# A hybrid attention and convolution mixer between two gated feed-forward blocks

A Trainium2 kernel in Tile, and a series of changes to it. Each change is traced through the code, then its result is given.

The kernel cuts every weight matrix into blocks of 256 rows and at most 512 columns and walks one list of them. The sync queue loads `raw` five blocks ahead, ScalarE and VectorE split it into float32r parts two blocks ahead, and TensorE adds three products per row tile and k step into two `acc` PSUM tiles. When a group's last block is multiplied, its `done` function reads the `acc` tiles; transposes, the convolution and the attention heads run as delayed calls and as generators that advance one step per block. All SBUF tiles come from pool `sb` and all PSUM tiles from `ps`, where four `wk` and four `acc` slots fill the eight banks. The framework derives every semaphore from the tile accesses, and tiles of one name share their slots.

## The inputs

The reference program's inputs, by name, type and shape:

~~~text
x: float32 [1, 256, 2048]
ffn1_norm: float32 [1, 2048]
ffn1_w1: float32 [1, 2048, 5632]
ffn1_w3: float32 [1, 2048, 5632]
ffn1_w2: float32 [1, 5632, 2048]
mix_norm: float32 [1, 2048]
w_in: float32 [1, 2048, 13568]
conv_w: float32 [1, 3, 1, 512]
attn_sinks: float32 [1, 8]
w_branch: float32 [1, 4, 512, 2048]
w_out: float32 [1, 2048, 2048]
ffn2_norm: float32 [1, 2048]
ffn2_w1: float32 [1, 2048, 5632]
ffn2_w3: float32 [1, 2048, 5632]
ffn2_w2: float32 [1, 5632, 2048]
final_norm: float32 [2048]
~~~

## The kernel

This version passes the check below.

~~~python
from contextlib import ExitStack
import concourse.bass as bass
import concourse.tile as tile
from concourse import mybir
from concourse.masks import make_identity
from concourse._compat import with_exitstack
F32 = mybir.dt.float32
F32R = mybir.dt.float32r
AF = mybir.ActivationFunctionType
OP = mybir.AluOpType
AX = mybir.AxisListType
P = 128
D = 2048
S = 256
NT = S // P
DFF = 5632
NK = D // P
NF = DFF // P
NQ = 512
KB = 2
LA = 2
HD = 64
WARM = 10
EPS = 1e-6
BIG = 1e30
QSCALE = HD ** -0.5
QA, KA, VA, QB, KBR, VB, QC = (i * 512 for i in range(7))
KC = 3584
BG, CG, HH = 3840, 4352, 4864
GATE = 5376
@with_exitstack
def hybrid_mixer_kernel(
    ctx: ExitStack,
    tc: tile.TileContext,
    x: bass.AP,
    ffn1_norm: bass.AP,
    ffn1_w1: bass.AP,
    ffn1_w3: bass.AP,
    ffn1_w2: bass.AP,
    mix_norm: bass.AP,
    w_in: bass.AP,
    conv_w: bass.AP,
    attn_sinks: bass.AP,
    w_branch: bass.AP,
    w_out: bass.AP,
    ffn2_norm: bass.AP,
    ffn2_w1: bass.AP,
    ffn2_w3: bass.AP,
    ffn2_w2: bass.AP,
    final_norm: bass.AP,
    out: bass.AP,
):
    nc = tc.nc
    sb = ctx.enter_context(tc.tile_pool(name="sb", bufs=1))
    ps = ctx.enter_context(tc.tile_pool(name="ps", bufs=4, space=bass.MemoryType.PSUM))
    ctx.enter_context(tc.manual_schedule())
    ident = sb.tile([P, P], F32, name="ident")
    make_identity(nc, ident)
    gain = sb.tile([NK, P], F32, name="gain")
    nc.sync.dma_start(gain, ffn1_norm[0].rearrange("(k p) -> k p", p=P))
    vecs = sb.tile([44, P], F32, name="vecs")
    sinks = sb.tile([P, 8], F32, name="sinks")
    vt = sb.tile([P, 60], F32, name="vt")
    gains = [vt[:, i * NK:(i + 1) * NK] for i in range(3)]
    taps = vt[:, 48:60]
    xr = {(t, c): sb.tile([P, NQ], F32, name=f"x{t}_{c}") for c in range(4) for t in range(NT)}
    def load_vectors():
        for i, g in enumerate((mix_norm, ffn2_norm)):
            nc.scalar.dma_start(vecs[i * NK:(i + 1) * NK, :], g[0].rearrange("(k p) -> k p", p=P))
        nc.scalar.dma_start(vecs[32:44, :], conv_w[0, :, 0, :].rearrange("j (k p) -> (j k) p", p=P))
        nc.scalar.dma_start(sinks, bass.AP(tensor=attn_sinks.tensor, offset=attn_sinks.offset,
                                           ap=[[0, P], [1, 8]]))
    def columns(dst, src, n):
        tp = ps.tile([P, NQ], F32, name="wk")
        nc.tensor.transpose(tp[:, :n], src, ident[:n, :n])
        nc.vector.tensor_copy(dst, tp[:, :n])
    dist_a = sb.tile([P, 384], F32, name="dist_a")
    dist_c = sb.tile([P, 384], F32, name="dist_c")
    strict = sb.tile([P, P], F32, name="strict")
    uneg = sb.tile([P, P], F32, name="uneg")
    nones = sb.tile([P, P], F32, name="nones")
    mhalf = sb.tile([P, 2], F32, name="mhalf")
    def constants():
        nc.gpsimd.memset(mhalf, -0.5)
        nc.gpsimd.iota(dist_a[:, :P], pattern=[[-1, P]], base=0, channel_multiplier=1,
                       allow_small_or_imprecise_dtypes=True)
        nc.gpsimd.iota(dist_a[:, P:], pattern=[[-1, S]], base=P, channel_multiplier=1,
                       allow_small_or_imprecise_dtypes=True)
        for lo, n, b in ((0, P, 0), (P, S, P)):
            nc.gpsimd.affine_select(out=dist_a[:, lo:lo + n], in_=dist_a[:, lo:lo + n],
                                    pattern=[[-1, n]], compare_op=OP.is_ge, fill=BIG, base=b,
                                    channel_multiplier=1)
        nc.gpsimd.tensor_copy(dist_c, dist_a)
        nc.gpsimd.affine_select(out=dist_c[:, P:2 * P], in_=dist_a[:, P:2 * P], pattern=[[1, P]],
                                compare_op=OP.is_gt, fill=BIG, base=0, channel_multiplier=-1)
        nc.gpsimd.memset(nones, -1.0)
        nc.gpsimd.memset(strict, 1.0)
        nc.gpsimd.affine_select(out=strict, in_=strict, pattern=[[1, P]], compare_op=OP.is_gt,
                                fill=0.0, base=0, channel_multiplier=-1)
        nc.gpsimd.affine_select(out=uneg, in_=nones, pattern=[[-1, P]], compare_op=OP.is_gt,
                                fill=0.0, base=0, channel_multiplier=1)
    blocks = []
    after = {}
    chains = []
    posts = {}
    class Group:
        def __init__(self, w, row0, nk, col0, n, stat, done):
            self.n, self.nk, self.stat, self.done = n, nk, stat, done
            self.ps = None
            for k0 in range(0, nk, KB):
                ap = w[row0 + k0 * P:row0 + (k0 + KB) * P, col0:col0 + n]
                blocks.append([self, k0, ap.rearrange("(k p) n -> p k n", p=P), None, None])
    raws = {}
    def load(i):
        if i < 8 and i % 2 == 0:
            for t in range(NT):
                c = i // 2
                nc.sync.dma_start(xr[t, c], x[0, t * P:(t + 1) * P, c * NQ:(c + 1) * NQ])
        if i < len(blocks):
            g, k0, ap = blocks[i][:3]
            raws[i] = sb.tile([P, KB, NQ], F32, name="raw", bufs=6)
            if i == 0:
                for k in range(KB):
                    nc.sync.dma_start(raws[i][:, k, :g.n], ap[:, k])
            else:
                nc.sync.dma_start(raws[i][:, :, :g.n], ap)
    def split(i):
        if i < len(blocks):
            n = blocks[i][0].n
            raw = raws.pop(i)[:, :, :n]
            left = len(blocks) - i
            if LA < left <= n_last:
                hi = [sb.tile([P, NT, S], F32R, name="xhi", bufs=8) for _ in range(KB)]
                lo = [sb.tile([P, NT, S], F32R, name="xlo", bufs=8) for _ in range(KB)]
                hi = [h.rearrange("p t s -> p (t s)") for h in hi]
                lo = [h.rearrange("p t s -> p (t s)") for h in lo]
                pieces = [(h, l, raw[:, k]) for k, (h, l) in enumerate(zip(hi, lo))]
            else:
                hi = sb.tile([P, KB, NQ], F32R, name="whi", bufs=LA + 1)[:, :, :n]
                lo = sb.tile([P, KB, NQ], F32R, name="wlo", bufs=LA + 1)[:, :, :n]
                pieces = [(hi, lo, raw)]
                if i == 0:
                    pieces = [(hi[:, k], lo[:, k], raw[:, k]) for k in range(KB)]
                hi, lo = ([a[:, k] for k in range(KB)] for a in (hi, lo))
            for h, l, r in pieces:
                nc.scalar.copy(h, r)
                nc.vector.tensor_sub(l, r, h.bitcast(F32))
            blocks[i][3:] = [hi, lo]
    def multiply(i, tiles=range(NT)):
        g, k0, _, hi, lo = blocks[i]
        if g.ps is None:
            g.ps = [ps.tile([P, NQ], F32, name="acc") for _ in range(NT)]
        for k in range(k0, k0 + KB):
            for t in tiles:
                sh, sl = g.stat(k, t)
                o = g.ps[t][:, :g.n]
                wh, wl = hi[k - k0], lo[k - k0]
                nc.tensor.matmul(o, sl, wh, start=(k == 0), stop=False)
                nc.tensor.matmul(o, sh, wl, start=False, stop=False)
                nc.tensor.matmul(o, sh, wh, start=False, stop=(k == g.nk - 1))
        return k0 + KB == g.nk
    now = [0]
    def later(d, f, *a):
        posts.setdefault(now[0] + d, []).append((f, a))
    def run_chains():
        for ch in chains[:2]:
            if ch[1] <= now[0]:
                try:
                    gap = next(ch[0])
                    ch[1] = now[0] + gap
                except StopIteration:
                    chains.remove(ch)
                return
    def split_to(hi, lo, src, scale=None):
        if scale is None:
            nc.scalar.copy(hi, src)
            nc.vector.tensor_sub(lo, src, hi.bitcast(F32))
        else:
            nc.scalar.activation(hi, src, AF.Copy, scale=scale)
            nc.vector.scalar_tensor_tensor(lo, src, scale, hi.bitcast(F32), op0=OP.mult,
                                           op1=OP.subtract)
    class Norm:
        def __init__(self, i):
            self.i = i
            self.ss = sb.tile([P, NT, 4], F32, name=f"ss{i}")
            self.r = sb.tile([P, NT], F32, name=f"rstd{i}")
            self.hi, self.lo = {}, {}
        def squares(self, c, tiles=range(NT)):
            for t in tiles:
                junk = sb.tile([P, NQ], F32, name="junk")
                nc.scalar.activation(junk, xr[t, c], AF.Square, accum_out=self.ss[:, t, c:c + 1])
        def rstd(self, t0=0, t1=NT):
            ts = slice(t0, t1)
            v = sb.tile([P, t1 - t0], F32, name=f"var{self.i}_{t0}")
            nc.vector.tensor_reduce(v, self.ss[:, ts], axis=AX.X, op=OP.add)
            nc.vector.tensor_scalar(v, v, 1.0 / D, EPS, op0=OP.mult, op1=OP.add)
            r = self.r[:, ts]
            nc.gpsimd.tensor_tensor(r, v, mhalf[:, ts], op=OP.pow)
            e = sb.tile([P, t1 - t0], F32, name=f"err{self.i}_{t0}")
            nc.vector.tensor_mul(e, r, r)
            nc.vector.tensor_mul(e, e, v)
            nc.vector.tensor_scalar(e, e, -0.5, 1.5, op0=OP.mult, op1=OP.add)
            nc.vector.tensor_mul(r, r, e)
        def transposed(self, c, halves=(0, 1)):
            for j in halves:
                tp = ps.tile([P, 2, S], F32, name="wk")
                for k in range(2):
                    for t in range(NT):
                        o = (2 * j + k) * P
                        nc.tensor.transpose(tp[:, k, t * P:(t + 1) * P], xr[t, c][:, o:o + P], ident)
                hi = sb.tile([P, 2, S], F32R, name="xhi", bufs=8)
                lo = sb.tile([P, 2, S], F32R, name="xlo", bufs=8)
                for k in range(2):
                    kt = 4 * c + 2 * j + k
                    split_to(hi[:, k], lo[:, k], tp[:, k], gains[self.i][:, kt:kt + 1])
                    self.hi[kt], self.lo[kt] = hi[:, k], lo[:, k]
        def stat(self, k, t):
            s = slice(t * P, (t + 1) * P)
            return self.hi[k][:, s], self.lo[k][:, s]
    class Parts:
        def __init__(self):
            self.hi, self.lo = {}, {}
        def chunk(self, c):
            if c not in self.hi:
                self.hi[c] = sb.tile([P, 4, S], F32R, name="hhi", bufs=5)
                self.lo[c] = sb.tile([P, 4, S], F32R, name="hlo", bufs=5)
            return self.hi[c], self.lo[c]
        def fill(self, c, src):
            hi, lo = self.chunk(c)
            for j in range(2):
                tp = ps.tile([P, 2, S], F32, name="wk")
                for k in range(2):
                    for t in range(NT):
                        o = (2 * j + k) * P
                        nc.tensor.transpose(tp[:, k, t * P:(t + 1) * P], src[t][:, o:o + P], ident)
                split_to(hi[:, 2 * j:2 * j + 2], lo[:, 2 * j:2 * j + 2], tp)
        def stat(self, base):
            def f(k, t):
                c, j = divmod(base + k, 4)
                s = slice(t * P, (t + 1) * P)
                return self.hi[c][:, j, s], self.lo[c][:, j, s]
            return f
    def tmp(n=NQ, name="tmp"):
        return sb.tile([P, NQ], F32, name=name, bufs=6)
    def swiglu(norm, w1, w3, w2, finish):
        for part, (c0, c1) in enumerate(((0, 4), (4, 8), (8, 11))):
            h = Parts()
            for c in range(c0, c1):
                act = {}
                def gated(p, act=act):
                    for t in range(NT):
                        sig = tmp()
                        nc.scalar.activation(sig, p[t], AF.Sigmoid, scale=norm.r[:, t:t + 1])
                        act[t] = tmp()
                        nc.vector.scalar_tensor_tensor(act[t], p[t], norm.r[:, t:t + 1], sig,
                                                       op0=OP.mult, op1=OP.mult)
                def product(p, act=act, i=c - c0, h=h):
                    hs = {}
                    for t in range(NT):
                        hs[t] = tmp()
                        nc.vector.scalar_tensor_tensor(hs[t], p[t], norm.r[:, t:t + 1], act[t],
                                                       op0=OP.mult, op1=OP.mult)
                    later(2, h.fill, i, hs)
                Group(w1[0], 0, NK, c * NQ, NQ, norm.stat, gated)
                Group(w3[0], 0, NK, c * NQ, NQ, norm.stat, product)
            for c in range(4):
                def add(p, tiles=range(NT), c=c, part=part):
                    for t in tiles:
                        nc.vector.scalar_tensor_tensor(xr[t, c], p[t], 0.5, xr[t, c], op0=OP.mult,
                                                       op1=OP.add)
                    if part == 2:
                        finish(c, tiles)
                Group(w2[0], c0 * NQ, (c1 - c0) * 4, c * NQ, NQ, h.stat(0), add)
    def next_norm(norm):
        def f(c, tiles):
            norm.squares(c)
            if c == 3:
                norm.rstd()
            later(2, norm.transposed, c)
        return f
    y = {n: Parts() for n in range(4)}
    def y_part(n):
        return y[n].chunk(0)
    def mixer(norm, finish):
        r8 = sb.tile([P, NT], F32, name="r8")
        def proj(scale, dst):
            def f(p):
                for t in range(NT):
                    o = dst(t)
                    nc.scalar.activation(o, p[t][:, :o.shape[-1]], AF.Copy, scale=scale[:, t:t + 1])
            return f
        def tposed(dst, src, blks):
            for j in range(0, blks, 2):
                n = min(2, blks - j)
                tp = ps.tile([P, 2, S], F32, name="wk")
                for k in range(n):
                    for t in range(NT):
                        o = (j + k) * P
                        nc.tensor.transpose(tp[:, k, t * P:(t + 1) * P], src[t][:, o:o + P], ident)
                nc.vector.tensor_copy(dst[:, j:j + n], tp[:, :n])
        def to_heads(col, scale, name, n=NQ):
            box = []
            def f(p):
                st = {}
                for t in range(NT):
                    st[t] = tmp()
                    nc.scalar.activation(st[t], p[t], AF.Copy, scale=scale[:, t:t + 1])
                box.append(sb.tile([P, 4, S], F32, name=name, bufs=2 if name == "q" else 1))
                later(2, tposed, box[0], st, 4)
            Group(w_in[0], 0, NK, col, NQ, norm.stat, f)
            return box
        def values(col, then):
            def f(p):
                dst = sb.tile([P, NT, NQ], F32, name="v")
                for t in range(NT):
                    nc.vector.tensor_scalar_mul(dst[:, t], p[t], norm.r[:, t:t + 1])
                then(dst)
            Group(w_in[0], 0, NK, col, NQ, norm.stat, f)
        def at(*shape):
            return sb.tile([P, *shape], F32, name="at", bufs=5)
        def start(g):
            chains.append([g, now[0] + 2])
        cv = {}
        def conv_in(key):
            def f(p):
                cv[key] = {}
                for t in range(NT):
                    cv[key][t] = tmp()
                    if key != "u":
                        nc.scalar.activation(cv[key][t], p[t], AF.Copy, scale=norm.r[:, t:t + 1])
                    else:
                        nc.vector.scalar_tensor_tensor(cv[key][t], p[t], norm.r[:, t:t + 1],
                                                       cv["c"][t], op0=OP.mult, op1=OP.mult)
                if key == "u":
                    for j in range(2):
                        start(conv(j))
            return f
        def conv(j):
            hi, lo = y_part(3)
            ut = at(2, S + 2)
            nc.vector.memset(ut[:, :, :2], 0.0)
            tp = ps.tile([P, 2, S], F32, name="wk")
            tb = ps.tile([P, 2, S], F32, name="wk")
            for k in range(2):
                for t in range(NT):
                    o = (2 * j + k) * P
                    nc.tensor.transpose(tp[:, k, t * P:(t + 1) * P], cv["u"][t][:, o:o + P], ident)
                    nc.tensor.transpose(tb[:, k, t * P:(t + 1) * P], cv["b"][t][:, o:o + P], ident)
            nc.scalar.copy(ut[:, :, 2:], tp)
            o = at(2, S)
            for k in range(2):
                b = 2 * j + k
                nc.vector.tensor_scalar_mul(o[:, k], ut[:, k, 2:], taps[:, 8 + b:9 + b])
                for i in (1, 0):
                    nc.vector.scalar_tensor_tensor(o[:, k], ut[:, k, i:i + S],
                                                   taps[:, 4 * i + b:4 * i + b + 1], o[:, k],
                                                   op0=OP.mult, op1=OP.add)
            nc.vector.tensor_mul(o, o, tb)
            split_to(hi[:, 2 * j:2 * j + 2], lo[:, 2 * j:2 * j + 2], o)
            yield 1
        def weighted(n, pair, pT, v, heads):
            hi, lo = y_part(n)
            o = ps.tile([P, NQ], F32, name="wk")
            for h in range(2):
                rows, cols = slice(h * HD, (h + 1) * HD), slice(heads[h] * HD, (heads[h] + 1) * HD)
                nc.tensor.matmul(o[rows, :S], v[:, 0, cols], pT[:, h, :S], start=True, stop=False)
                nc.tensor.matmul(o[rows, P:S], v[:, 1, cols], pT[:, h, S:], start=False, stop=True)
            split_to(hi[:, pair], lo[:, pair], o[:, :S])
        def softmax(n, pair, qT, kT, v, dist, slopes, sink, vheads):
            lg = at(2, 384)
            sc = [ps.tile([P, NQ], F32, name="wk") for _ in range(2)]
            for h in range(2):
                q = qT[h * HD:(h + 1) * HD, pair, :]
                k = kT[h * HD:(h + 1) * HD]
                nc.tensor.matmul(sc[h][:, :P], q[:, :P], k[:, :P], start=True, stop=True)
                nc.tensor.matmul(sc[h][:, P:384], q[:, P:], k, start=True, stop=True)
            for h in range(2):
                nc.vector.scalar_tensor_tensor(lg[:, h], dist, -slopes[2 * pair + h],
                                               sc[h][:, :384], op0=OP.mult, op1=OP.add)
            yield 1
            st = sb.tile([P, 4, 2, 2], F32, name="st", bufs=3)
            m, l = st[:, 0], st[:, 1]
            nc.vector.tensor_reduce(m[:, 0], lg[:, :, :P], axis=AX.X, op=OP.max)
            nc.vector.tensor_reduce(m[:, 1], lg[:, :, P:], axis=AX.X, op=OP.max)
            if sink is not None:
                sk = sink[:, None, 2 * pair:2 * pair + 2].to_broadcast([P, 2, 2])
                nc.vector.tensor_max(m, m, sk)
            nc.vector.tensor_scalar_mul(m, m, -1.0)
            if sink is not None:
                nc.vector.tensor_tensor(st[:, 2], m, sk, op=OP.add)
            yield 1
            if sink is not None:
                nc.scalar.activation(st[:, 3], st[:, 2], AF.Exp)
            for h in range(2):
                for t, a, b in ((0, 0, P), (1, P, 384)):
                    nc.scalar.activation(lg[:, h, a:b], lg[:, h, a:b], AF.Exp,
                                         bias=m[:, t, h:h + 1], accum_out=l[:, t, h:h + 1])
            yield 1
            if sink is not None:
                nc.vector.tensor_add(l, l, st[:, 3])
            nc.vector.reciprocal(l, l)
            for h in range(2):
                for t, a, b in ((0, 0, P), (1, P, 384)):
                    nc.vector.tensor_scalar_mul(lg[:, h, a:b], lg[:, h, a:b], l[:, t, h:h + 1])
            yield 1
            pT = at(2, 384)
            for h in range(2):
                tp = ps.tile([P, NQ], F32, name="wk")
                for i in range(3):
                    b = slice(i * P, (i + 1) * P)
                    nc.tensor.transpose(tp[:, b], lg[:, h, b], ident)
                if h:
                    nc.vector.tensor_copy(pT[:, h], tp[:, :384])
                else:
                    nc.scalar.copy(pT[:, h], tp[:, :384])
            yield 1
            weighted(n, pair, pT, v, vheads)
            yield 1
        def sticks(n, pair, qT, kT, v):
            z = [ps.tile([P, NQ], F32, name="wk") for _ in range(2)]
            for h in range(2):
                q = qT[h * HD:(h + 1) * HD, pair, :]
                k = kT[h * HD:(h + 1) * HD]
                nc.tensor.matmul(z[h][:, :S], k[:, :P], q, start=True, stop=True)
                nc.tensor.matmul(z[h][:, S:384], k[:, P:], q[:, P:], start=True, stop=True)
            e = at(2, 384)
            for h in range(2):
                nc.scalar.activation(e[:, h], z[h][:, :384], AF.Abs)
            nc.scalar.activation(e, e, AF.Exp, scale=-1.0)
            yield 1
            nc.scalar.activation(e, e, AF.Ln, bias=1.0)
            yield 1
            def diagonal(a):
                d = a.rearrange("p h (b c) -> p h b c", c=P)[:, :, 0:3:2, :]
                nc.vector.tensor_mul(d, d, strict[:, None, None, :].to_broadcast([P, 2, 2, P]))
            sp = at(2, 384)
            for h in range(2):
                nc.vector.scalar_tensor_tensor(sp[:, h], z[h][:, :384], 0.0, e[:, h], op0=OP.max,
                                               op1=OP.add)
            diagonal(sp)
            yield 1
            ls = at(2, 384)
            for h in range(2):
                nc.vector.scalar_tensor_tensor(ls[:, h], z[h][:, :384], 0.0, e[:, h], op0=OP.min,
                                               op1=OP.subtract)
            yield 1
            af = [ps.tile([P, NQ], F32, name="wk") for _ in range(2)]
            for h in range(2):
                nc.tensor.matmul(af[h][:, :S], uneg, sp[:, h, :S], start=True, stop=False)
                nc.tensor.matmul(af[h][:, P:S], nones, sp[:, h, S:], start=False, stop=True)
                nc.tensor.matmul(af[h][:, S:384], uneg, sp[:, h, S:], start=True, stop=True)
            for h in range(2):
                nc.vector.tensor_add(ls[:, h], ls[:, h], af[h][:, :384])
            yield 1
            nc.scalar.activation(ls, ls, AF.Exp)
            yield 1
            diagonal(ls)
            yield 1
            weighted(n, pair, ls, v, (2 * pair, 2 * pair + 1))
            yield 1
        merged = {}
        mt = Parts()
        order = (3, 2, 0, 1)
        def branches(n):
            for c in range(4):
                g = {}
                def gate(p, g=g):
                    for t in range(NT):
                        g[t] = tmp()
                        nc.scalar.activation(g[t], p[t], AF.Sigmoid, scale=norm.r[:, t:t + 1])
                def branch(p, g=g, n=n, c=c):
                    for t in range(NT):
                        if n == order[0]:
                            merged[t, c] = sb.tile([P, NQ], F32, name=f"merged{t}_{c}")
                            nc.vector.tensor_mul(merged[t, c], g[t], p[t])
                        else:
                            nc.vector.tensor_mul(g[t], g[t], p[t])
                            nc.vector.tensor_add(merged[t, c], merged[t, c], g[t])
                    if n == order[-1]:
                        later(2, mt.fill, c, {t: merged[t, c] for t in range(NT)})
                Group(w_in[0], 0, NK, GATE + n * D + c * NQ, NQ, norm.stat, gate)
                Group(w_branch[0, n], 0, 4, c * NQ, NQ, y[n].stat(0), branch)
        slopes = [2.0 ** (-8.0 * i / 16) for i in range(1, 17)]
        def scaled(p):
            nc.vector.tensor_scalar_mul(r8, norm.r, QSCALE)
            conv_in("b")(p)
        Group(w_in[0], 0, NK, BG, NQ, norm.stat, scaled)
        Group(w_in[0], 0, NK, CG, NQ, norm.stat, conv_in("c"))
        Group(w_in[0], 0, NK, HH, NQ, norm.stat, conv_in("u"))
        qc = to_heads(QC, r8, "q")
        kc = sb.tile([P, 2, S], F32, name="kc")
        vc = sb.tile([P, NT, P], F32, name="vc")
        def kv_c(p):
            st = {}
            for t in range(NT):
                st[t] = tmp()
                d = st[t][:, :S].rearrange("p (h r e) -> p h r e", h=2, r=2)
                src = p[t][:, :P].rearrange("p (h e) -> p h e", h=2)
                for i in range(2):
                    nc.scalar.activation(d[:, :, i], src, AF.Copy, scale=norm.r[:, t:t + 1])
                nc.vector.tensor_scalar_mul(vc[:, t], p[t][:, P:S], norm.r[:, t:t + 1])
            later(2, tposed, kc, st, 2)
            for pair in range(4):
                chains.append([softmax(2, pair, qc[0], kc[:, pair // 2, :], vc, dist_c, slopes[:8],
                                       sinks, (pair // 2, pair // 2)), now[0] + 4])
        Group(w_in[0], 0, NK, KC, S, norm.stat, kv_c)
        qa = to_heads(QA, r8, "q")
        ka = to_heads(KA, norm.r, "k")
        def run_a(va):
            for pair in range(4):
                start(softmax(0, pair, qa[0], ka[0][:, pair, :], va, dist_a, slopes[8:], None,
                              (2 * pair, 2 * pair + 1)))
        values(VA, run_a)
        branches(order[0])
        qb = to_heads(QB, r8, "q")
        kb = to_heads(KBR, norm.r, "k")
        def run_b(vb):
            for pair in range(4):
                start(sticks(1, pair, qb[0], kb[0][:, pair, :], vb))
        values(VB, run_b)
        for n in order[1:]:
            branches(n)
        for c in range(4):
            def add(p, c=c):
                for t in range(NT):
                    nc.vector.tensor_add(xr[t, c], xr[t, c], p[t])
                finish(c, None)
            Group(w_out[0], 0, NK, c * NQ, NQ, mt.stat(0), add)
    fin = Norm(3)
    fg = {}
    def final(c, tiles):
        fin.squares(c, tiles)
        for t in tiles:
            nc.vector.tensor_mul(xr[t, c], xr[t, c], fg[c // 2][:, c % 2])
            if c == 3:
                fin.rstd(t, t + 1)
                for i in (3, 0, 1, 2):
                    if i == 2:
                        nc.scalar.activation(xr[t, i], xr[t, i], AF.Copy, scale=fin.r[:, t:t + 1])
                    else:
                        nc.vector.tensor_scalar_mul(xr[t, i], xr[t, i], fin.r[:, t:t + 1])
                    nc.sync.dma_start(out[0, t * P:(t + 1) * P, i * NQ:(i + 1) * NQ], xr[t, i])
    def load_final_gain():
        for i in range(2):
            fg[i] = sb.tile([P, 2, NQ], F32, name="q", bufs=2)
            nc.scalar.dma_start(fg[i], bass.AP(tensor=final_norm.tensor,
                                               offset=final_norm.offset + i * 2 * NQ,
                                               ap=[[0, P], [NQ, 2], [1, NQ]]))
    norms = [Norm(i) for i in range(3)]
    swiglu(norms[0], ffn1_w1, ffn1_w3, ffn1_w2, next_norm(norms[1]))
    mixer(norms[1], next_norm(norms[2]))
    n_mixer = len(blocks)
    swiglu(norms[2], ffn2_w1, ffn2_w3, ffn2_w2, final)
    n_last = blocks[-1][0].nk // KB
    for i in range(5):
        load(i)
    load_vectors()
    ready = sb.tile([P, 1], F32, name="ready")
    nc.scalar.copy(ready, ident[:, :1])
    warm = ps.tile([P, NQ], F32, name="wk")
    for _ in range(WARM):
        nc.tensor.matmul(warm[:, :P], ident, ident, start=True, stop=True)
    constants()
    columns(gains[0], gain, NK)
    for i in range(LA):
        norms[0].transposed(0, (i,))
        split(i)
    for i in range(len(blocks)):
        now[0] = i
        load(i + 5)
        split(i + LA)
        if 0 < i < 7:
            c, j = divmod(i + 1, 2)
            norms[0].transposed(c, (j,))
            if j:
                norms[0].squares(c - 1)
        if i == 7:
            norms[0].squares(3)
            norms[0].rstd()
            columns(vt[:, NK:], vecs, 44)
        g = blocks[i][0]
        if i + n_last < len(blocks):
            if multiply(i):
                g.done(g.ps)
        elif multiply(i, (0,)):
            g.done(g.ps, (0,))
            for j in range(n_last):
                multiply(i + 1 - n_last + j, (1,))
            g.done(g.ps, (1,))
        for f, a in posts.pop(i, []):
            f(*a)
        run_chains()
        if i == n_mixer + 40:
            load_final_gain()
    assert not posts and not chains
_INS = ["x", "ffn1_norm", "ffn1_w1", "ffn1_w3", "ffn1_w2", "mix_norm", "w_in", "conv_w",
        "attn_sinks", "w_branch", "w_out", "ffn2_norm", "ffn2_w1", "ffn2_w3", "ffn2_w2",
        "final_norm"]
_OUTS = [((1, 256, 2048), "float32")]
def kernel(**inputs):
    import numpy as _np
    import concourse.bacc as _bacc
    import concourse.tile as _tile
    from concourse import mybir as _mybir
    from concourse.bass_utils import run_bass_kernel_spmd as _run
    nc = _bacc.Bacc("TRN2", target_bir_lowering=False, num_devices=1)
    arrays, args = {}, []
    for name in _INS:
        a = _np.ascontiguousarray(inputs[name])
        arrays[f"in_{name}_dram"] = a
        args.append(nc.dram_tensor(f"in_{name}_dram", a.shape, _mybir.dt.from_np(a.dtype), kind="ExternalInput").ap())
    for i, (shape, dtype) in enumerate(_OUTS):
        dt = _mybir.dt.from_np(_np.dtype(dtype))
        args.append(nc.dram_tensor(f"out_{i}_dram", shape, dt, kind="ExternalOutput").ap())
    with _tile.TileContext(nc) as tc:
        hybrid_mixer_kernel(tc, *args)
    r = _run(nc, [arrays], core_ids=[0])
    got = tuple(r.results[0][f"out_{i}_dram"] for i in range(len(_OUTS)))
    return got[0]
~~~

## The check

Each version is built for the chip and then run in the instruction-level simulator with its race detector on. The run must end, and the outputs must be finite and agree with the reference within bounds. A version can fail by a data race (a PSUM bank conflict among them), a semaphore race, a deadlock, NaN or inf, wrong values, a read of memory that it has not written, or a refusal by the build. The simulator fills memory that was never written with NaN and refuses most reads of bytes that still belong to an earlier tile. Tile gives a tile its slot at its first write; tiles of one tag take their slots in the order in which the code first writes them, while other ready work may be reordered; a deadlock over slots is found when the kernel is built.

## Change 1, to the kernel above

~~~diff
--- before.py
+++ after.py
@@ -51,16 +51,18 @@
     out: bass.AP,
 ):
     nc = tc.nc
+    first = ctx.enter_context(tc.tile_pool(name="first", bufs=1))
+    ops = ctx.enter_context(tc.tile_pool(name="ops", bufs=1))
     sb = ctx.enter_context(tc.tile_pool(name="sb", bufs=1))
     ps = ctx.enter_context(tc.tile_pool(name="ps", bufs=4, space=bass.MemoryType.PSUM))
     ctx.enter_context(tc.manual_schedule())
-    ident = sb.tile([P, P], F32, name="ident")
+    ident = first.tile([P, P], F32, name="ident")
     make_identity(nc, ident)
     gain = sb.tile([NK, P], F32, name="gain")
     nc.sync.dma_start(gain, ffn1_norm[0].rearrange("(k p) -> k p", p=P))
     vecs = sb.tile([44, P], F32, name="vecs")
-    sinks = sb.tile([P, 8], F32, name="sinks")
-    vt = sb.tile([P, 60], F32, name="vt")
+    sinks = first.tile([P, 8], F32, name="sinks")
+    vt = first.tile([P, 60], F32, name="vt")
     gains = [vt[:, i * NK:(i + 1) * NK] for i in range(3)]
     taps = vt[:, 48:60]
     xr = {(t, c): sb.tile([P, NQ], F32, name=f"x{t}_{c}") for c in range(4) for t in range(NT)}
@@ -74,12 +76,12 @@
         tp = ps.tile([P, NQ], F32, name="wk")
         nc.tensor.transpose(tp[:, :n], src, ident[:n, :n])
         nc.vector.tensor_copy(dst, tp[:, :n])
-    dist_a = sb.tile([P, 384], F32, name="dist_a")
-    dist_c = sb.tile([P, 384], F32, name="dist_c")
+    dist_a = first.tile([P, 384], F32, name="dist_a")
+    dist_c = first.tile([P, 384], F32, name="dist_c")
     strict = sb.tile([P, P], F32, name="strict")
     uneg = sb.tile([P, P], F32, name="uneg")
     nones = sb.tile([P, P], F32, name="nones")
-    mhalf = sb.tile([P, 2], F32, name="mhalf")
+    mhalf = first.tile([P, 24], F32, name="mhalf")
     def constants():
         nc.gpsimd.memset(mhalf, -0.5)
         nc.gpsimd.iota(dist_a[:, :P], pattern=[[-1, P]], base=0, channel_multiplier=1,
@@ -118,7 +120,7 @@
                 nc.sync.dma_start(xr[t, c], x[0, t * P:(t + 1) * P, c * NQ:(c + 1) * NQ])
         if i < len(blocks):
             g, k0, ap = blocks[i][:3]
-            raws[i] = sb.tile([P, KB, NQ], F32, name="raw", bufs=6)
+            raws[i] = ops.tile([P, KB, NQ], F32, name="raw", bufs=6)
             if i == 0:
                 for k in range(KB):
                     nc.sync.dma_start(raws[i][:, k, :g.n], ap[:, k])
@@ -130,14 +132,14 @@
             raw = raws.pop(i)[:, :, :n]
             left = len(blocks) - i
             if LA < left <= n_last:
-                hi = [sb.tile([P, NT, S], F32R, name="xhi", bufs=8) for _ in range(KB)]
-                lo = [sb.tile([P, NT, S], F32R, name="xlo", bufs=8) for _ in range(KB)]
+                hi = [ops.tile([P, NT, S], F32R, name="xhi", bufs=8) for _ in range(KB)]
+                lo = [ops.tile([P, NT, S], F32R, name="xlo", bufs=8) for _ in range(KB)]
                 hi = [h.rearrange("p t s -> p (t s)") for h in hi]
                 lo = [h.rearrange("p t s -> p (t s)") for h in lo]
                 pieces = [(h, l, raw[:, k]) for k, (h, l) in enumerate(zip(hi, lo))]
             else:
-                hi = sb.tile([P, KB, NQ], F32R, name="whi", bufs=LA + 1)[:, :, :n]
-                lo = sb.tile([P, KB, NQ], F32R, name="wlo", bufs=LA + 1)[:, :, :n]
+                hi = ops.tile([P, KB, NQ], F32R, name="whi", bufs=LA + 1)[:, :, :n]
+                lo = ops.tile([P, KB, NQ], F32R, name="wlo", bufs=LA + 1)[:, :, :n]
                 pieces = [(hi, lo, raw)]
                 if i == 0:
                     pieces = [(hi[:, k], lo[:, k], raw[:, k]) for k in range(KB)]
@@ -208,8 +210,8 @@
                     for t in range(NT):
                         o = (2 * j + k) * P
                         nc.tensor.transpose(tp[:, k, t * P:(t + 1) * P], xr[t, c][:, o:o + P], ident)
-                hi = sb.tile([P, 2, S], F32R, name="xhi", bufs=8)
-                lo = sb.tile([P, 2, S], F32R, name="xlo", bufs=8)
+                hi = ops.tile([P, 2, S], F32R, name="xhi", bufs=8)
+                lo = ops.tile([P, 2, S], F32R, name="xlo", bufs=8)
                 for k in range(2):
                     kt = 4 * c + 2 * j + k
                     split_to(hi[:, k], lo[:, k], tp[:, k], gains[self.i][:, kt:kt + 1])
@@ -222,8 +224,8 @@
             self.hi, self.lo = {}, {}
         def chunk(self, c):
             if c not in self.hi:
-                self.hi[c] = sb.tile([P, 4, S], F32R, name="hhi", bufs=5)
-                self.lo[c] = sb.tile([P, 4, S], F32R, name="hlo", bufs=5)
+                self.hi[c] = ops.tile([P, 4, S], F32R, name="hhi", bufs=5)
+                self.lo[c] = ops.tile([P, 4, S], F32R, name="hlo", bufs=5)
             return self.hi[c], self.lo[c]
         def fill(self, c, src):
             hi, lo = self.chunk(c)
~~~

The change moves most of the constants to a pool `first` and the weight and operand tiles to a pool `ops`, both opened before `sb`, and widens `mhalf` to 24 columns. Two things are to be checked: whether the three pools together fit in an SBUF partition, and whether `split` and `transposed` still draw `xhi` and `xlo` from the same slots.

`first` holds `ident` 512, `sinks` 32, `vt` 256 after padding to 32 bytes, `dist_a` and `dist_c` 3,072 and `mhalf` 96: 3,968 bytes per partition. `ops` holds `raw` 24,576, `whi` and `wlo` 24,576, `xhi` and `xlo` 32,768, `hhi` and `hlo` 40,960: 122,880. `sb` keeps 85,312. The sum is 212,160 of about 212,800 usable bytes, 64 more than in the single pool, all from `mhalf`. Its `memset` writes all 24 columns, and `mhalf[:, ts]` reads columns 0 and 1. The pools fit.

Both allocation sites, in `split` and in `transposed`, name `ops` with `name="xhi", bufs=8` or `name="xlo", bufs=8`, and `[P, NT, S]` equals `[P, 2, S]`. Eight slots per tag stay shared. A norm fills eight: four chunks, two halves each. The last blocks with `left` 6, 5, 4 and 3 fill eight: two per block. `norms[2]` is last read before the four final `w2` groups, and `split` reaches `left` 6 inside those groups, so every slot's last reader stands earlier in the code.

Verdict: it passes the check.

Result: the version passed the check.

## Change 2, on top of change 1

~~~diff
--- before.py
+++ after.py
@@ -56,7 +56,7 @@
     sb = ctx.enter_context(tc.tile_pool(name="sb", bufs=1))
     ps = ctx.enter_context(tc.tile_pool(name="ps", bufs=4, space=bass.MemoryType.PSUM))
     ctx.enter_context(tc.manual_schedule())
-    ident = first.tile([P, P], F32, name="ident")
+    ident = sb.tile([P, P], F32, name="ident")
     make_identity(nc, ident)
     gain = sb.tile([NK, P], F32, name="gain")
     nc.sync.dma_start(gain, ffn1_norm[0].rearrange("(k p) -> k p", p=P))
@@ -132,8 +132,8 @@
             raw = raws.pop(i)[:, :, :n]
             left = len(blocks) - i
             if LA < left <= n_last:
-                hi = [ops.tile([P, NT, S], F32R, name="xhi", bufs=8) for _ in range(KB)]
-                lo = [ops.tile([P, NT, S], F32R, name="xlo", bufs=8) for _ in range(KB)]
+                hi = [sb.tile([P, NT, S], F32R, name="xhi", bufs=8) for _ in range(KB)]
+                lo = [sb.tile([P, NT, S], F32R, name="xlo", bufs=8) for _ in range(KB)]
                 hi = [h.rearrange("p t s -> p (t s)") for h in hi]
                 lo = [h.rearrange("p t s -> p (t s)") for h in lo]
                 pieces = [(h, l, raw[:, k]) for k, (h, l) in enumerate(zip(hi, lo))]
@@ -210,8 +210,8 @@
                     for t in range(NT):
                         o = (2 * j + k) * P
                         nc.tensor.transpose(tp[:, k, t * P:(t + 1) * P], xr[t, c][:, o:o + P], ident)
-                hi = ops.tile([P, 2, S], F32R, name="xhi", bufs=8)
-                lo = ops.tile([P, 2, S], F32R, name="xlo", bufs=8)
+                hi = sb.tile([P, 2, S], F32R, name="xhi", bufs=8)
+                lo = sb.tile([P, 2, S], F32R, name="xlo", bufs=8)
                 for k in range(2):
                     kt = 4 * c + 2 * j + k
                     split_to(hi[:, k], lo[:, k], tp[:, k], gains[self.i][:, kt:kt + 1])
@@ -224,8 +224,8 @@
             self.hi, self.lo = {}, {}
         def chunk(self, c):
             if c not in self.hi:
-                self.hi[c] = ops.tile([P, 4, S], F32R, name="hhi", bufs=5)
-                self.lo[c] = ops.tile([P, 4, S], F32R, name="hlo", bufs=5)
+                self.hi[c] = sb.tile([P, 4, S], F32R, name="hhi", bufs=5)
+                self.lo[c] = sb.tile([P, 4, S], F32R, name="hlo", bufs=5)
             return self.hi[c], self.lo[c]
         def fill(self, c, src):
             hi, lo = self.chunk(c)
~~~

The change returns `ident` and the `xhi`, `xlo`, `hhi` and `hlo` tiles to pool `sb`, leaving `raw`, `whi` and `wlo` in `ops`. Two things are to be checked: whether every allocation site of `xhi` and `xlo` names the same pool, so that their eight slots stay shared, and whether the pools `first`, `ops` and `sb` together fit in an SBUF partition.

`xhi` and `xlo` are allocated in two functions: `split`, in the branch `LA < left <= n_last`, and `Norm.transposed`. Both now write `sb.tile` with the same names and `bufs=8`, and each tile is 2 × 256 × 4 = 2,048 bytes. One pool therefore reserves one set of eight slots per tag. `norms[2]` fills eight and is last read by the `w3` group of chunk 10; the four `w2` groups that follow have 24 blocks, and only `split` calls made within them put the eight late weight pieces into these slots. The old tiles' readers all stand earlier in the code.

`first` drops `ident` and holds 3,968 − 512 = 3,456 bytes per partition. `ops` holds `raw` 24,576 and `whi` with `wlo` 24,576: 49,152. `sb` had 85,312 and gains 512 for `ident`, 32,768 for `xhi` and `xlo`, and 40,960 for `hhi` and `hlo`: 159,552. The sum is 212,160, the same as in the version it starts from, and about 650 bytes below the about 212,800 usable. Every tile moved is counted in exactly one pool.

Verdict: it passes the check.

Result: the version passed the check.

## Change 3, on top of change 1

~~~diff
--- before.py
+++ after.py
@@ -132,8 +132,8 @@
             raw = raws.pop(i)[:, :, :n]
             left = len(blocks) - i
             if LA < left <= n_last:
-                hi = [ops.tile([P, NT, S], F32R, name="xhi", bufs=8) for _ in range(KB)]
-                lo = [ops.tile([P, NT, S], F32R, name="xlo", bufs=8) for _ in range(KB)]
+                hi = [sb.tile([P, NT, S], F32R, name="xhi", bufs=8) for _ in range(KB)]
+                lo = [sb.tile([P, NT, S], F32R, name="xlo", bufs=8) for _ in range(KB)]
                 hi = [h.rearrange("p t s -> p (t s)") for h in hi]
                 lo = [h.rearrange("p t s -> p (t s)") for h in lo]
                 pieces = [(h, l, raw[:, k]) for k, (h, l) in enumerate(zip(hi, lo))]
~~~

The change takes the `xhi` and `xlo` tiles that `split` allocates for the last blocks from `sb`, while `transposed` keeps taking its own from `ops`. Two things are to be checked: whether eight slots per tag hold all the pieces that the second pass of `multiply` still reads, and whether SBUF has room for these tags in both pools.

`n_last` is 12 // 2 = 6. For `left` 6, 5, 4 and 3 `split` allocates two `xhi` and two `xlo` tiles per block, eight per tag. The blocks with `left` 2 and 1 use `whi` and `wlo`, which have three slots. The second pass, `multiply(i + 1 - n_last + j, (1,))`, reads all of these, so eight tiles per tag stay alive until it. With `bufs=8` in `sb`, where no other code draws these names, eight slots hold them.

Slots are shared by name only within one pool. `transposed` still calls `ops.tile` for `xhi` and `xlo`, so `ops` goes on reserving 2 × 8 × 2,048 = 32,768 bytes per partition for them and stays at 122,880. `sb` reserves another 32,768 and rises from 85,312 to 118,080. `first` adds 3,968.

The sum is 244,928 bytes against about 212,800 usable. After `first` and `ops`, at most 86,144 bytes remain, and `sb` asks for at least 31,936 more than that. The two sets are never busy together, but both are reserved, so the pool `sb` cannot be placed.

Verdict: the build refuses it.

Result: the version was refused by the build.

~~~text
ValueError: Not enough space for pool "sb" with 115.3125 kb per partition, max_allocated=0 in MemoryType.SB. There was 83.96875 kb per partition left
  Pool allocated at kernel.py:56
  line 618, in kernel: hybrid_mixer_kernel(tc, *args)
~~~

## Change 4, to the kernel above

~~~diff
--- before.py
+++ after.py
@@ -51,10 +51,12 @@
     out: bass.AP,
 ):
     nc = tc.nc
+    first = ctx.enter_context(tc.tile_pool(name="first", bufs=1))
+    ops = ctx.enter_context(tc.tile_pool(name="ops", bufs=1))
     sb = ctx.enter_context(tc.tile_pool(name="sb", bufs=1))
-    ps = ctx.enter_context(tc.tile_pool(name="ps", bufs=4, space=bass.MemoryType.PSUM))
+    ps = ctx.enter_context(tc.tile_pool(name="ps", bufs=3, space=bass.MemoryType.PSUM))
     ctx.enter_context(tc.manual_schedule())
-    ident = sb.tile([P, P], F32, name="ident")
+    ident = first.tile([P, P], F32, name="ident")
     make_identity(nc, ident)
     gain = sb.tile([NK, P], F32, name="gain")
     nc.sync.dma_start(gain, ffn1_norm[0].rearrange("(k p) -> k p", p=P))
~~~

The change opens pools `first` and `ops`, places `ident` in `first`, and lowers the `bufs` of the PSUM pool `ps` from four to three. Two things are to be checked: whether three `acc` slots let a group begin while the previous group's pair is being read, and whether three `wk` slots serve `fill` and `tposed` while `sticks` holds both `z` tiles.

Each group draws two `acc` tiles of one bank each. When `multiply(i)` returns true, `g.done(g.ps)` reads both, and that call stands before the next group's first `multiply`. With one pair in two slots, the next group's tile for `t` 0 takes the third slot, and its tile for `t` 1 takes the slot freed by the previous `done`. Those reads wait only for work earlier in the code, so no circle forms. The final group first writes its second tile only in the second pass.

`sticks` holds `z[0]` and `z[1]` in `wk` from its first step to its fourth. `run_chains` advances one chain per block, and a chain that yields 1 is ready again at the next block, so no other chain draws `wk` in that time. `fill` and `tposed` take one `wk` tile per pass, which `split_to` or `tensor_copy` reads in the same call. That makes 2 + 1 = 3. `af` comes after the last read of `z`. Every other function holds at most two `wk` tiles at a time and reads them in the step that fills them. Six banks of eight are used, and moving `ident` leaves the SBUF total unchanged.

Verdict: it passes the check.

Result: the version passed the check.

## Change 5, on top of change 1

~~~diff
--- before.py
+++ after.py
@@ -52,6 +52,7 @@
 ):
     nc = tc.nc
     first = ctx.enter_context(tc.tile_pool(name="first", bufs=1))
+    hs = ctx.enter_context(tc.tile_pool(name="hs", bufs=1))
     ops = ctx.enter_context(tc.tile_pool(name="ops", bufs=1))
     sb = ctx.enter_context(tc.tile_pool(name="sb", bufs=1))
     ps = ctx.enter_context(tc.tile_pool(name="ps", bufs=4, space=bass.MemoryType.PSUM))
@@ -113,6 +114,12 @@
                 ap = w[row0 + k0 * P:row0 + (k0 + KB) * P, col0:col0 + n]
                 blocks.append([self, k0, ap.rearrange("(k p) n -> p k n", p=P), None, None])
     raws = {}
+    def wide(name):
+        t = ops.tile([P, KB * NQ + 16], F32R, name=name, bufs=LA + 1)
+        return t[:, :KB * NQ].rearrange("p (k n) -> p k n", k=KB)
+    def narrow(name):
+        t = ops.tile([P, 2 * S + 16], F32R, name=name, bufs=8)
+        return t[:, :2 * S].rearrange("p (k s) -> p k s", k=2)
     def load(i):
         if i < 8 and i % 2 == 0:
             for t in range(NT):
@@ -120,7 +127,7 @@
                 nc.sync.dma_start(xr[t, c], x[0, t * P:(t + 1) * P, c * NQ:(c + 1) * NQ])
         if i < len(blocks):
             g, k0, ap = blocks[i][:3]
-            raws[i] = ops.tile([P, KB, NQ], F32, name="raw", bufs=6)
+            raws[i] = hs.tile([P, KB, NQ], F32, name="raw", bufs=6)
             if i == 0:
                 for k in range(KB):
                     nc.sync.dma_start(raws[i][:, k, :g.n], ap[:, k])
@@ -132,14 +139,14 @@
             raw = raws.pop(i)[:, :, :n]
             left = len(blocks) - i
             if LA < left <= n_last:
-                hi = [ops.tile([P, NT, S], F32R, name="xhi", bufs=8) for _ in range(KB)]
-                lo = [ops.tile([P, NT, S], F32R, name="xlo", bufs=8) for _ in range(KB)]
+                hi = [narrow("xhi") for _ in range(KB)]
+                lo = [narrow("xlo") for _ in range(KB)]
                 hi = [h.rearrange("p t s -> p (t s)") for h in hi]
                 lo = [h.rearrange("p t s -> p (t s)") for h in lo]
                 pieces = [(h, l, raw[:, k]) for k, (h, l) in enumerate(zip(hi, lo))]
             else:
-                hi = ops.tile([P, KB, NQ], F32R, name="whi", bufs=LA + 1)[:, :, :n]
-                lo = ops.tile([P, KB, NQ], F32R, name="wlo", bufs=LA + 1)[:, :, :n]
+                hi = sb.tile([P, KB, NQ], F32R, name="whi", bufs=LA + 1)[:, :, :n]
+                lo = sb.tile([P, KB, NQ], F32R, name="wlo", bufs=LA + 1)[:, :, :n]
                 pieces = [(hi, lo, raw)]
                 if i == 0:
                     pieces = [(hi[:, k], lo[:, k], raw[:, k]) for k in range(KB)]
@@ -189,7 +196,7 @@
             self.hi, self.lo = {}, {}
         def squares(self, c, tiles=range(NT)):
             for t in tiles:
-                junk = sb.tile([P, NQ], F32, name="junk")
+                junk = sb.tile([P, NQ], mybir.dt.bfloat16, name="junk")
                 nc.scalar.activation(junk, xr[t, c], AF.Square, accum_out=self.ss[:, t, c:c + 1])
         def rstd(self, t0=0, t1=NT):
             ts = slice(t0, t1)
@@ -210,8 +217,8 @@
                     for t in range(NT):
                         o = (2 * j + k) * P
                         nc.tensor.transpose(tp[:, k, t * P:(t + 1) * P], xr[t, c][:, o:o + P], ident)
-                hi = ops.tile([P, 2, S], F32R, name="xhi", bufs=8)
-                lo = ops.tile([P, 2, S], F32R, name="xlo", bufs=8)
+                hi = narrow("xhi")
+                lo = narrow("xlo")
                 for k in range(2):
                     kt = 4 * c + 2 * j + k
                     split_to(hi[:, k], lo[:, k], tp[:, k], gains[self.i][:, kt:kt + 1])
@@ -224,8 +231,8 @@
             self.hi, self.lo = {}, {}
         def chunk(self, c):
             if c not in self.hi:
-                self.hi[c] = ops.tile([P, 4, S], F32R, name="hhi", bufs=5)
-                self.lo[c] = ops.tile([P, 4, S], F32R, name="hlo", bufs=5)
+                self.hi[c] = hs.tile([P, 4, S], F32R, name="hhi", bufs=5)
+                self.lo[c] = hs.tile([P, 4, S], F32R, name="hlo", bufs=5)
             return self.hi[c], self.lo[c]
         def fill(self, c, src):
             hi, lo = self.chunk(c)
~~~

The change moves `raw`, `hhi` and `hlo` to a new pool `hs` and `whi` and `wlo` to `sb`, pads `xhi` and `xlo` through `narrow`, and makes `junk` bfloat16. Two things are to be checked: whether the sums that `squares` puts in `ss` keep the needed precision with a bfloat16 `junk`, and whether the padded tiles and all pools fit in SBUF.

`squares` runs `nc.scalar.activation(junk, xr[t, c], AF.Square, accum_out=self.ss[:, t, c:c + 1])`. No line reads `junk`; `rstd` reduces `self.ss`, which stays F32. The Trainium skill, "ScalarE activation tables: per-element evaluation and per-set limits", states that the accumulator output adds the fp32 results. The rounding to bfloat16 touches only the discarded output, so the sums are unchanged.

`first` holds 3,968 bytes per partition. `hs` holds `raw` 24,576 and `hhi` with `hlo` 40,960: 65,536. `narrow` allocates (512 + 16) × 4 = 2,112 bytes, eight times for each of two names: 33,792 in `ops`. `wide` is never called. `sb` goes from 85,312 to 108,864: plus 24,576 for `whi` and `wlo`, minus 1,024 for `junk`. The sum is 212,160 of about 212,800.

`narrow` returns only the first 512 columns as `[P, 2, S]`, so the unwritten padding is never read and `"p t s -> p (t s)"` still merges. `load` and `chunk` see the pool `hs`; `product` binds its own local `hs`.

Verdict: it passes the check.

Result: the version passed the check.

## Change 6, on top of change 5

~~~diff
--- before.py
+++ after.py
@@ -62,8 +62,8 @@
     gain = sb.tile([NK, P], F32, name="gain")
     nc.sync.dma_start(gain, ffn1_norm[0].rearrange("(k p) -> k p", p=P))
     vecs = sb.tile([44, P], F32, name="vecs")
-    sinks = first.tile([P, 8], F32, name="sinks")
-    vt = first.tile([P, 60], F32, name="vt")
+    sinks = sb.tile([P, 8], F32, name="sinks")
+    vt = sb.tile([P, 60], F32, name="vt")
     gains = [vt[:, i * NK:(i + 1) * NK] for i in range(3)]
     taps = vt[:, 48:60]
     xr = {(t, c): sb.tile([P, NQ], F32, name=f"x{t}_{c}") for c in range(4) for t in range(NT)}
@@ -77,8 +77,8 @@
         tp = ps.tile([P, NQ], F32, name="wk")
         nc.tensor.transpose(tp[:, :n], src, ident[:n, :n])
         nc.vector.tensor_copy(dst, tp[:, :n])
-    dist_a = first.tile([P, 384], F32, name="dist_a")
-    dist_c = first.tile([P, 384], F32, name="dist_c")
+    dist_a = sb.tile([P, 384], F32, name="dist_a")
+    dist_c = sb.tile([P, 384], F32, name="dist_c")
     strict = sb.tile([P, P], F32, name="strict")
     uneg = sb.tile([P, P], F32, name="uneg")
     nones = sb.tile([P, P], F32, name="nones")
@@ -145,8 +145,8 @@
                 lo = [h.rearrange("p t s -> p (t s)") for h in lo]
                 pieces = [(h, l, raw[:, k]) for k, (h, l) in enumerate(zip(hi, lo))]
             else:
-                hi = sb.tile([P, KB, NQ], F32R, name="whi", bufs=LA + 1)[:, :, :n]
-                lo = sb.tile([P, KB, NQ], F32R, name="wlo", bufs=LA + 1)[:, :, :n]
+                hi = wide("whi")[:, :, :n]
+                lo = wide("wlo")[:, :, :n]
                 pieces = [(hi, lo, raw)]
                 if i == 0:
                     pieces = [(hi[:, k], lo[:, k], raw[:, k]) for k in range(KB)]
@@ -160,6 +160,14 @@
         if g.ps is None:
             g.ps = [ps.tile([P, NQ], F32, name="acc") for _ in range(NT)]
         for k in range(k0, k0 + KB):
+            if i >= n_mixer and len(tiles) == NT:
+                wh, wl = hi[k - k0], lo[k - k0]
+                for j in range(3):
+                    for t in tiles:
+                        sh, sl = g.stat(k, t)
+                        nc.tensor.matmul(g.ps[t][:, :g.n], (sl, sh, sh)[j], (wh, wl, wh)[j],
+                                         start=(k == 0 and j == 0), stop=(k == g.nk - 1 and j == 2))
+                continue
             for t in tiles:
                 sh, sl = g.stat(k, t)
                 o = g.ps[t][:, :g.n]
~~~

The change moves `sinks`, `vt`, `dist_a` and `dist_c` to `sb`, takes `whi` and `wlo` from padded tiles in `ops`, and interleaves both row tiles' matmuls in the second feed-forward. Two things are to be checked: whether the four pools fit in SBUF with the padding, and whether `start` and `stop` mark exactly the first and last matmul of each `acc` tile.

`first` keeps `ident` and `mhalf`: 608 bytes per partition. `hs` holds `raw`, `hhi` and `hlo`: 65,536. In `ops`, `narrow` takes 16 × 2,112 = 33,792, and `wide` takes (1024 + 16) × 4 = 4,160 bytes, three times for each of `whi` and `wlo`: 24,960. `sb` loses `whi` and `wlo` and gains 32 + 256 + 3,072 = 3,360 for the moved constants: 108,864 − 24,576 + 3,360 = 87,648. The sum is 212,544 of about 212,800 usable, so all four pools fit. `wide` returns only the first 1024 columns; the padding is never read.

The new branch needs `i >= n_mixer` and two row tiles. For each `acc` tile it issues `sl·wh`, `sh·wl`, `sh·wh` per k. `start` holds only at k 0 and `j` 0, `stop` only at k `g.nk - 1` and `j` 2: its first and last matmul. Each `acc` tile is a whole bank, so one tile's `start` clears nothing of the other. `n_mixer` is a group boundary, and the last group, exactly six blocks, passes `(0,)` or `(1,)` and keeps the old loop throughout.

Verdict: it passes the check.

Result: the version passed the check.

## Change 7, on top of change 5

~~~diff
--- before.py
+++ after.py
@@ -145,8 +145,8 @@
                 lo = [h.rearrange("p t s -> p (t s)") for h in lo]
                 pieces = [(h, l, raw[:, k]) for k, (h, l) in enumerate(zip(hi, lo))]
             else:
-                hi = sb.tile([P, KB, NQ], F32R, name="whi", bufs=LA + 1)[:, :, :n]
-                lo = sb.tile([P, KB, NQ], F32R, name="wlo", bufs=LA + 1)[:, :, :n]
+                hi = wide("whi")[:, :, :n]
+                lo = wide("wlo")[:, :, :n]
                 pieces = [(hi, lo, raw)]
                 if i == 0:
                     pieces = [(hi[:, k], lo[:, k], raw[:, k]) for k in range(KB)]
@@ -160,6 +160,14 @@
         if g.ps is None:
             g.ps = [ps.tile([P, NQ], F32, name="acc") for _ in range(NT)]
         for k in range(k0, k0 + KB):
+            if i >= n_mixer and len(tiles) == NT:
+                wh, wl = hi[k - k0], lo[k - k0]
+                for j in range(3):
+                    for t in tiles:
+                        sh, sl = g.stat(k, t)
+                        nc.tensor.matmul(g.ps[t][:, :g.n], (sl, sh, sh)[j], (wh, wl, wh)[j],
+                                         start=(k == 0 and j == 0), stop=(k == g.nk - 1 and j == 2))
+                continue
             for t in tiles:
                 sh, sl = g.stat(k, t)
                 o = g.ps[t][:, :g.n]
@@ -196,7 +204,7 @@
             self.hi, self.lo = {}, {}
         def squares(self, c, tiles=range(NT)):
             for t in tiles:
-                junk = sb.tile([P, NQ], mybir.dt.bfloat16, name="junk")
+                junk = sb.tile([P, NQ], F32, name="junk")
                 nc.scalar.activation(junk, xr[t, c], AF.Square, accum_out=self.ss[:, t, c:c + 1])
         def rstd(self, t0=0, t1=NT):
             ts = slice(t0, t1)
~~~

The change takes `whi` and `wlo` from padded tiles in `ops`, interleaves both row tiles' matmuls in the second feed-forward, and makes `junk` float32 again. Two things are to be checked: whether each `acc` tile still sees `start` only on its first matmul and `stop` only on its last, and whether SBUF holds the padding of `wide` together with the larger `junk`.

The new branch runs when `i >= n_mixer` and both row tiles are asked for. Per k it issues, for each `acc` tile, `sl·wh` with `j` 0, `sh·wl` with `j` 1 and `sh·wh` with `j` 2. `start` is true only at k 0 with `j` 0, `stop` only at k `g.nk - 1` with `j` 2. The two tiles lie in separate banks, and `n_mixer` is a group boundary, so each accumulation is marked correctly.

`first` holds 3,968 bytes per partition and `hs` 65,536. In `ops`, `narrow` takes 16 × 2,112 = 33,792. `wide` takes 1040 × 4 = 4,160 bytes, three slots for each of two names: 24,960, which is 384 more than the unpadded tiles. `ops` is 58,752.

`sb` gives up 24,576 for `whi` and `wlo`, and `junk` grows from 1,024 to 2,048: 108,864 − 24,576 + 1,024 = 85,312. The sum is 213,568 bytes, while 208 KiB is 212,992. The last SBUF pool, `sb`, lacks at least 576 bytes and cannot be placed.

Verdict: the build refuses it.

Result: the version was refused by the build.

~~~text
ValueError: Not enough space for pool "sb" with 83.3125 kb per partition, max_allocated=0 in MemoryType.SB. There was 82.59375 kb per partition left
  Pool allocated at kernel.py:57
  line 633, in kernel: hybrid_mixer_kernel(tc, *args)
~~~

## Change 8, on top of change 5

~~~diff
--- before.py
+++ after.py
@@ -145,8 +145,8 @@
                 lo = [h.rearrange("p t s -> p (t s)") for h in lo]
                 pieces = [(h, l, raw[:, k]) for k, (h, l) in enumerate(zip(hi, lo))]
             else:
-                hi = sb.tile([P, KB, NQ], F32R, name="whi", bufs=LA + 1)[:, :, :n]
-                lo = sb.tile([P, KB, NQ], F32R, name="wlo", bufs=LA + 1)[:, :, :n]
+                hi = wide("whi")[:, :, :n]
+                lo = wide("wlo")[:, :, :n]
                 pieces = [(hi, lo, raw)]
                 if i == 0:
                     pieces = [(hi[:, k], lo[:, k], raw[:, k]) for k in range(KB)]
@@ -160,6 +160,14 @@
         if g.ps is None:
             g.ps = [ps.tile([P, NQ], F32, name="acc") for _ in range(NT)]
         for k in range(k0, k0 + KB):
+            if i >= n_mixer and len(tiles) == NT:
+                wh, wl = hi[k - k0], lo[k - k0]
+                for j in range(3):
+                    for t in tiles:
+                        sh, sl = g.stat(k, t)
+                        nc.tensor.matmul(g.ps[t][:, :g.n], (sl, sh, sh)[j], (wh, wl, wh)[j],
+                                         start=(k == 0 and j == 0), stop=(k == g.nk - 1 and j == 2))
+                continue
             for t in tiles:
                 sh, sl = g.stat(k, t)
                 o = g.ps[t][:, :g.n]
~~~

The change takes `whi` and `wlo` from padded tiles in `ops` through `wide`, and interleaves the matmuls of both row tiles in the second feed-forward. Two things are to be checked: whether the padded `whi` and `wlo` still leave all pools within an SBUF partition, and whether each `acc` tile gets `start` on its first matmul alone and `stop` on its last.

`wide` allocates (1024 + 16) × 4 = 4,160 bytes, three slots for each of `whi` and `wlo`: 24,960 per partition. With 16 × 2,112 = 33,792 from `narrow`, `ops` is 58,752. `first` holds 3,968 and `hs` 65,536. `sb` gives up 24,576 for the two tags and keeps the 1,024-byte bfloat16 `junk`: 108,864 − 24,576 = 84,288. The sum is 212,544 of about 212,800 usable bytes, so the pools fit. `wide` returns the first 1024 columns as `[P, 2, 512]`, and the padding is neither written nor read.

In the second feed-forward, blocks with both row tiles take the new branch. Each `acc` tile receives `sl·wh`, `sh·wl`, `sh·wh` per k, the old order. `start=(k == 0 and j == 0)` is true for its first matmul alone, and `stop=(k == g.nk - 1 and j == 2)` for its last. The tiles alternate, but each owns a 2 KiB bank, and a `start` clears bits only in its own bank. Groups do not straddle `n_mixer`, and the last group's six blocks pass one row tile each, so no group mixes both loops.

Verdict: it passes the check.

Result: the version passed the check.
